# A change to a kernel

A Trainium2 kernel in raw Bass. Each change is traced through the code before it is run; then its result is given, and at the end why.

## The inputs

From the reference program:

~~~python
D_MODEL = 1024
BATCH = 1
SEQ = 256
DEPTH = 2
D_FF = 2816
FFN_HALF = 0.5
DN_HEAD_DIM = 128
DN_HEADS = D_MODEL // 128
DN_WIDTH = DN_HEADS * DN_HEAD_DIM
DN_CONV = 4
DN_CHUNK = 64
SB_HEAD_DIM = 128
SB_HEADS = D_MODEL // 128
SB_WIDTH = SB_HEADS * SB_HEAD_DIM
SB_BLOCK = 128
IN_SIZES = (3 * DN_WIDTH, DN_WIDTH, DN_HEADS, DN_HEADS, SB_WIDTH, SB_WIDTH, SB_WIDTH, D_MODEL, D_MODEL)
N_IN = 4 * DN_WIDTH + 2 * DN_HEADS + 3 * SB_WIDTH + 2 * D_MODEL
RMS_EPS = 1e-6
L2_EPS = 1e-6
HEAD_DIM = 64
MLA_HEADS = 6
MLA_NOPE = 64
MLA_ROPE = 32
MLA_V = 64
MLA_Q_RANK = 256
MLA_KV_RANK = 128
ROPE_THETA = 10000.0
MLA_Q_BLOCK = 128
MOBA_HEADS = 6
MOBA_BLOCK = 256
MOBA_TOPK = 3
MOBA_Q_CHUNK = 32
DIL_PATTERNS = ((128, 1), (512, 4), (2048, 16))
DIL_GROUP_HEADS = 4
DIL_HEADS = DIL_GROUP_HEADS * len(DIL_PATTERNS)
N_ALIBI = DIL_HEADS + MOBA_HEADS
N_BRANCHES = 3
NORM_EPS = 1e-6
NEG_INF = -1e30
MLA_IN = MLA_Q_RANK + MLA_KV_RANK + MLA_ROPE
MLA_OUT = MLA_HEADS * MLA_V
def setup_inputs(seed=0):
    out = dict(first_inputs(seed))
    for name, value in second_inputs(seed + 1).items():
        if name != "x":
            out[name + "_2"] = value
    return out
def setup_inputs(seed=0):
    import zlib
    import numpy as np
    out = dict(_drawn_inputs(seed))
    spreads = {}
    factors = {'ffn1_norm_2': 8.0,
     'mix_norm_2': 8.0,
     'q_norm_2': 8.0,
     'kv_norm_2': 8.0,
     'ffn2_norm_2': 8.0,
     'final_norm_2': 5.171}
    for name, (base, spread) in spreads.items():
        noise = np.random.default_rng([zlib.crc32(name.encode()), seed]).standard_normal(out[name].shape)
        drawn = base * np.exp(spread * noise) if base else spread * noise
        out[name] = jnp.asarray(drawn.astype(out[name].dtype))
    for name, factor in factors.items():
        out[name] = (out[name] * factor).astype(out[name].dtype)
    return out
~~~

## The kernel

This version passes the check below. Parts that the changes do not touch are left out, as marked.

~~~python
from contextlib import ExitStack
import numpy as np
import concourse.bass as bass
from concourse import mybir
F32 = mybir.dt.float32
F32R = mybir.dt.float32r
ACT = mybir.ActivationFunctionType
ALU = mybir.AluOpType
AX = mybir.AxisListType
ds = bass.ds
P = 128
D = 1024
# ... lines 13 to 24 left out
def const_table():
    j = np.arange(P)[:, None]
    i = np.arange(P)[None, :]
    parts = {
# ... lines 29 to 33 left out
        "neg_tri": -1.0 * (j >= i),
        "neg_ones": -np.ones((P, P)),
# ... lines 36 to 51 left out
    at, where = 0, {}
# ... lines 53 to 60 left out
    "q_norm_2", "w_uq_2", "kv_norm_2", "w_ukv_2", "w_br_mla_2", "w_br_moba_2", "w_br_dil_2", "w_out_2",
    "ffn2_norm_2", "ffn2_w_gate_2", "ffn2_w_up_2", "ffn2_w_down_2", "final_norm_2",
]
V_DN_OUT, V_SBQ, V_SBK, V_CONV = 0, 1, 2, 3
ROWS1 = V_CONV + 4 * 24
V_QN, V_KVN = 0, 2
ROWS2 = 3
BY_ROWS = ((0, 0), (0, 1), (1, 0), (1, 1))
BY_HALVES = ((0, 0), (1, 0), (0, 1), (1, 1))
MIX1 = ([("zr", 0), ("zr", 1), ("ba", 4096)] + [("k", 1024 + 256 * i) for i in range(4)] + [("q", 256 * i) for i in range(4)]
# ... lines 71 to 78 stand in the diff
        + [("gtr", (3872 + 1024 * b + 512 * n, h)) for n in range(2) for b in range(3) for h in range(2)])
OUT2 = [("brr", (n, h)) for n in range(2) for h in range(2)] + [("out", 0), ("out", 2), ("out", 4)] + [("out_half", 6), ("out_half", 7)]
def width(kind):
    return {"ba": KC * 16, "mvr": 4 * 416, "ckv": KC * 128, "uq": 2 * 576, "kv": 768, "out_half": D}.get(kind, ITEM)
def copies(kind):
    return {"g0": 2, "g1": 2, "b11": 2, "b21": 2, "mvr": 2, "brr": 2}.get(kind, 1)
START = RING
UNIT_PLAN = (("one", 0), ("one", 1), ("two", 2), ("one", 4), ("two", 5), ("one", 7), ("two", 8), ("one", 10))
ONES = [u for kind, u in UNIT_PLAN if kind == "one"]
TWOS = [u for kind, u in UNIT_PLAN if kind == "two"]
# ... lines 89 to 113 left out
class Phase:
    def __init__(self, base, loads, items, before):
        self.base, self.loads, self.items, self.before = base, list(loads), items, before
        self.slots, self.raws = split_slots(items), raw_slots(items)
    def former(self, j, of):
# ... lines 119 to 123 left out
    def freed(self, j):
        return max(self.base + (self.former(j, split_slots) + 1 + START), 1)
    def raw_freed(self, j):
        i = self.former(j, raw_slots)
        if i >= 0 and self.items[i][0] == "b21":
            u = self.items[i][1]
            i = self.items.index(("t3" if u == TWOS[0] else "b22", u))
# ... lines 131 to 154 left out
def build(nc, a, consts_dram, out_dram):
    where = const_table()[1]
    ncol = max(b for _, b in where.values())
    with ExitStack() as ctx:
        top = [(nc.sbuf_base + 63) // 64 * 64]
        def put(name, shape, dt=F32, at=None):
            here = top[0] if at is None else at
            t = nc.alloc_sbuf_tensor_at(name, [P] + shape, dt, offset=here)
            size = 4 * int(np.prod(shape))
            if at is None:
                top[0] = (here + size + 63) // 64 * 64
            assert here + size <= nc.sbuf_usable_end, (name, here + size, nc.sbuf_usable_end)
            return t
# ... lines 168 to 176 left out
        rstd = put("rstd", [NT])
        eps_col = put("eps_col", [4])
        dta = put("dt_alog", [2, LAYERS, HEADS])
        spare = put("spare", [START + 4])
        warm = put("warm", [1])
        zeros = put("zeros", [P], F32R)
        raw = [put(f"raw{s}", [ITEM]) for s in range(RING)]
        w_hi = [put(f"w_hi{s}", [ITEM], F32R) for s in range(RING)]
        w_lo = [put(f"w_lo{s}", [ITEM], F32R) for s in range(RING)]
        xn_at = top[0]
# ... lines 187 to 192 stand in the diff
        hid_lo = [put(f"hid_lo{u}", [2, T], F32R, at=shared + 10240 + 2048 * u) for u in range(2)]
        vrows = put("vrows", [4, P], at=shared + 14336)
        mix_hi = [put(f"x_mixed{i}_hi", [4, P], F32R, at=shared + 16384 + 2048 * i) for i in range(4)]
        mix_lo = [put(f"x_mixed{i}_lo", [4, P], F32R, at=shared + 24576 + 2048 * i) for i in range(4)]
        p1, p5, u2, u3 = (put(name, [512], at=shared + 32768 + 2048 * i)
                          for i, name in enumerate(("product1", "product5", "sum2", "sum3")))
        b12, b22, t14, t2 = (put(name, [ITEM], at=shared + 40960 + 8192 * i)
                             for i, name in enumerate(("block12", "block22", "sum_t1_t4", "sum_t2")))
        w_hi.append(put("w_hi3", [ITEM], F32R, at=shared + 73728))
        w_lo.append(put("w_lo3", [ITEM], F32R, at=shared + 81920))
# ... lines 203 to 206 left out
        C = {k: consts[:, lo:hi] for k, (lo, hi) in where.items()}
        ident, ones = C["ident"], C["ones"]
        bank = [ctx.enter_context(nc.psum_tensor(f"bank{b}", [P, 512], F32)) for b in range(8)]
        pair = [b[:, :].rearrange("p (c t) -> p c t", c=2) for b in bank]
        def sem(name):
            return ctx.enter_context(nc.semaphore(name))
# ... lines 213 to 230 left out
        s_lo = sem("item_lo")
# ... lines 232 to 234 left out
        s_used = sem("item_used")
# ... lines 236 to 273 left out
        def tok(c):
            return slice(P * c, P * c + P)
# ... lines 276 to 281 left out
        def cols(w, at, n=256):
# ... lines 283 to 285 left out
        def bring(sp, slot, dst, src, free=None):
            sp.lower_val(src.offset * 4)
            if free is not None:
                sp.wait_ge(s_lo, free)
            sp.dma_start(dst, src).then_inc(loaded[slot], 16)
# ... lines 291 to 302 left out
        def split_lo(dve, p, j):
            slot, kind = j % RING, p.items[j][0]
            dve.wait_ge(s_hi, p.base + (j + 1))
            dve.tensor_tensor(in_order(kind, slot, w_lo), as_loaded(kind, slot),
                              in_order(kind, slot, w_hi).bitcast(F32), ALU.subtract).then_inc(s_lo, 1)
        def split_lo_half(dve, p, j, h, done):
            slot, n = j % RING, width(p.items[j][0]) // 2
            s = slice(n * h, n * h + n)
            dve.wait_ge(s_hi, p.base + (j + 1))
            dve.tensor_tensor(w_lo[slot][:, s], raw[slot][:, s], w_hi[slot][:, s].bitcast(F32),
                              ALU.subtract).then_inc(done, 1)
        def product(pe, out, a_hi, a_lo, b_hi, b_lo, start, stop, check=False):
            pe.matmul(out, a_hi, b_hi, start=start, stop=False, skip_group_check=check)
            pe.matmul(out, a_hi, b_lo, start=False, stop=False, skip_group_check=check)
            return pe.matmul(out, a_lo, b_hi, start=False, stop=stop, skip_group_check=check)
# ... lines 318 to 359 left out
        def half(n):
            return slice(512 * n, 512 * n + 512)
        def turned_x(order, c):
            t, n = order[c]
            s = slice(4 * n, 4 * n + 4)
# ... lines 365 to 393 left out
        def first_gain_dve(dve, c):
            t, n = BY_HALVES[c]
            dve.wait_ge(s_xT, c + 1)
            dve.tensor_tensor(b4[2 * t + n], b4[2 * t + n], bc(C["first_gain"][:, 4 * n:4 * n + 4], P),
                              ALU.mult).then_inc(s_x0, 1)
        def low_dve(dve, q, c, order):
            src, hi, lo = turned_x(order, c)
            dve.wait_ge(s_xhi, 4 * q + (c + 1))
            dve.tensor_tensor(lo, src, hi.bitcast(F32), ALU.subtract).then_inc(s_xlo, 1)
        def high_act(act, q, c, order):
            src, hi, _ = turned_x(order, c)
# ... lines 405 to 408 left out
            act.activation(hi, src, ACT.Copy).then_inc(s_xhi, 1)
# ... lines 410 to 416 left out
        def turn_pe(pe, q, c, order):
            t, n = order[c]
            if q:
                pe.wait_ge(s_xg, 4 * (q - 1) + (c + 1))
                src = xg[:, c, :]
            else:
                pe.wait_ge(s_xpart[min(c, 2)], 16)
                src = x[:, t, half(n)]
            for k in range(4):
                mm = pe.transpose(b4[2 * t + n][:, k, :], src[:, P * k:P * k + P], ident)
# ... lines 427 to 449 left out
        def first_ffn_act(act, p):
            def second_item(h, done):
                s = slice(1024 * h, 1024 * h + 1024)
# ... lines 453 to 469 left out
            root_act(act, slice(0, NT))
            act.activation(warm[:, :], eps_col[:, 0:1], ACT.Silu)
        def first_ffn_dve(dve, p, update):
            def low(h, ready, count, done):
                dve.wait_ge(ready, count)
                dve.tensor_tensor(first_rows(w_lo, h), first_rows(raw, h), first_rows(w_hi, h).bitcast(F32),
                                  ALU.subtract).then_inc(done, 1)
            def second_item(h, ready, count, done):
                s = slice(1024 * h, 1024 * h + 1024)
                dve.wait_ge(ready, count)
                dve.tensor_tensor(w_lo[1][:, s], raw[1][:, s], w_hi[1][:, s].bitcast(F32), ALU.subtract).then_inc(done, 1)
# ... lines 481 to 500 left out
        def to_ffn_act(act, q, p):
# ... lines 502 to 509 left out
            root_act(act, slice(0, NT))
# ... lines 511 to 527 left out
        def from_mixer_act(act, q, p):
# ... lines 529 to 540 left out
            root_act(act, slice(0, NT))
        def from_mixer_dve(dve, q, p, update):
# ... lines 543 to 547 left out
            dve.tensor_tensor(first_rows(w_lo, 0), first_rows(raw, 0), first_rows(w_hi, 0).bitcast(F32),
                              ALU.subtract).then_inc(s_late_lo, 1)
# ... lines 550 to 571 left out
            pe.wait_ge(s_gains, 16 * n_gains)
            for b in range(4):
                n = ROWS1 if b < 2 else ROWS2
                mm = pe.transpose(bank[7][:, P * b:P * b + n], vrows[0:n, b, :], ident[0:n, 0:n])
            mm.then_inc(s_vT, 1)
        def vecs_dve(dve):
            dve.wait_ge(s_vT, 1)
            for b in range(4):
                n = ROWS1 if b < 2 else ROWS2
                ins = dve.tensor_copy(vecs[b // 2][:, b % 2, 0:n], bank[7][:, P * b:P * b + n])
# ... lines 582 to 587 stand in the diff
            act.wait_ge(s_x, 4 * q + (c + 1))
            act.activation(squared[:, t, half(n)], x[:, t, half(n)], ACT.Square,
                           accum_out=squares[:, c:c + 1]).then_inc(s_sq, 1)
            act.drain()
        def token_root_act(act, q, t):
            act.wait_ge(s_base, NT * (q // 3) + (t + 1))
            act.activation(root[:, t:t + 1], squares[:, 2 * t + 1:2 * t + 2], ACT.Sqrt, bias=mean_square[:, t:t + 1],
                           scale=1.0 / D).then_inc(s_root, 1)
        def to_mixer_act(act, q, p, high_of_rows):
            split_hi(act, p, 0)
# ... lines 598 to 646 left out
        def ffn_sp(sp, p, q, f, gain_row, gate_w, gate_at, up_w, up_at, down_w):
            if f:
                bring_gain(sp, p, gain_row)
            def block(dst, k, u, free, done, of=s_lo):
                at = dst[:, :].rearrange("p (k s n) -> p k s n", k=4, s=2)
                k = slice(4 * k, 4 * k + 4)
# ... lines 653 to 667 left out
            if f == 0:
                dst = raw[0][:, :].rearrange("p (k s n) -> p k s n", k=4, s=2)
                for k, signal in ((slice(0, 2), s_first), (slice(2, 4), loaded[0])):
# ... lines 671 to 707 left out
        def gate_done(f, u, t):
            return f * UNITS * 2 + HIDE_ORDER.index((u, t)) + 1
        def hide_done(f, u, t):
            return f * UNITS + [v for v, tt in HIDE_ORDER if tt == t].index(u) + 1
# ... lines 712 to 719 left out
        def count(kinds, f, u, kind):
            return len(kinds) * (len(TWOS) * f + TWOS.index(u)) + (kinds.index(kind) + 1)
        def mixed_count(f, i):
            return 4 * f + MIXED.index(i) + 1
        def ffn_pe(pe, p, q, f):
# ... lines 725 to 730 left out
            def bank_free(u, t):
                kind, before = UNIT_PLAN[UNIT_PLAN.index(("one", u)) - 1] if ("one", u) in UNIT_PLAN else ("one", u - 1)
# ... lines 733 to 900 left out
        def third_sum_pool(pool, gate_w, gate_at, up_w, up_at):
            u = TWOS[0]
            at = b12[:, :].rearrange("p (k s n) -> p k s n", k=4, s=2)
            lower = slice(4, 8)
# ... lines 905 to 910 left out
        def ffn_act(act, p, q, f):
            h0 = turned_before(f)
            def hi(kind, u):
                j = FFN_AT[kind, u]
                if kind in LOADED_ALONE:
                    src = {"t1": t14, "t2": t2, "b22": b22, "t3": b12, "t4": t14}[kind]
                    if kind == "b22":
                        act.wait_ge(s_block22, 32 * (len(TWOS) * f + TWOS.index(u) + 1))
# ... lines 919 to 922 left out
                else:
                    src = raw[p.raws[j]]
                    act.wait_ge(loaded[p.raws[j]], p.loaded(j))
                act.wait_ge(s_used, p.freed(j))
                act.activation(w_hi[p.slots[j]][:, :], src[:, :], ACT.Copy).then_inc(s_hi, 1)
            def gate(u, t, src, dst):
                act.activation(dst, src, ACT.Silu, scale=rstd[:, t:t + 1]).then_inc(s_gact, 1)
            def first_gate(u):
                act.wait_ge(s_gu, f * len(ONES) + ONES.index(u) + 1)
# ... lines 932 to 1011 left out
        def ffn_dve(dve, p, q, f):
            h0 = turned_before(f)
            def lo(kind, u):
                j = FFN_AT[kind, u]
                if kind in LOADED_ALONE:
                    src = {"t1": t14, "t2": t2, "b22": b22, "t3": b12, "t4": t14}[kind]
                else:
                    src = raw[p.raws[j]]
                dve.wait_ge(s_hi, p.base + (j + 1))
                dve.tensor_tensor(w_lo[p.slots[j]][:, :], src[:, :], w_hi[p.slots[j]][:, :].bitcast(F32),
                                  ALU.subtract).then_inc(s_lo, 1)
# ... lines 1023 to 1028 left out
            def lo_hidden_rows(t):
                dve.wait_ge(s_hhi, h0 + UNITS + t)
                dve.tensor_tensor(hid_lo[0][:, :, tok(t)], pair[6][:, :, tok(t)], hid_hi[0][:, :, tok(t)].bitcast(F32),
                                  ALU.subtract).then_inc(s_hlo, 1)
            def lo_hidden(u):
                par = u % 2
                dve.wait_ge(s_hhi, h0 + u + 1)
                dve.tensor_tensor(hid_lo[par][:, :, :], pair[6 + par], hid_hi[par][:, :, :].bitcast(F32),
                                  ALU.subtract).then_inc(s_hlo, 1)
            def blocks_loaded(u):
                return 32 * (len(TWOS) * f + TWOS.index(u) + 1)
# ... lines 1040 to 1065 left out
            def mixed_lo(i):
                dve.wait_ge(s_xsumhi, mixed_count(f, i))
                dve.tensor_tensor(mix_lo[i][:, :, :], mixed[i][:, :, :], mix_hi[i][:, :, :].bitcast(F32),
                                  ALU.subtract).then_inc(s_xsumlo, 1)
            def first_ones():
                x21 = p1[:, :].rearrange("p (k t) -> p k t", k=4)
                dve.wait_ge(s_xcopy, f + 1)
                mix(0, b4[3], x21, ALU.subtract)
                mix(2, x21, b4[0], ALU.subtract)
# ... lines 1075 to 1080 left out
                mix(3, mixed[1][:, :, :], b4[1], ALU.subtract)
# ... lines 1082 to 1122 left out
            def two(u):
# ... lines 1124 to 1132 left out
                dve.tensor_tensor(u2[:, :], bank[4][:, :], p1[:, :], ALU.subtract).then_inc(s_outs, 1)
# ... lines 1134 to 1136 left out
                dve.tensor_tensor(u2[:, :], u2[:, :], bank[5][:, :], ALU.subtract).then_inc(s_outs, 1)
                lo("g0", u + 2)
                used("t3", u)
                dve.tensor_tensor(u3[:, :], bank[4][:, :], p1[:, :], ALU.subtract).then_inc(s_outs, 1)
                dve.wait_ge(s_copied, count(COPIES, f, u, "p5"))
                dve.wait_ge(s_outs, count(OUTS, f, u, "u3"))
                dve.tensor_tensor(p5[:, :], u3[:, :], p5[:, :], ALU.subtract).then_inc(s_outs, 1)
                used("t4", u)
                dve.tensor_tensor(u3[:, :], bank[5][:, :], u3[:, :], ALU.subtract).then_inc(s_outs, 1)
# ... lines 1146 to 1216 left out
        outer = put("outer", [32 * 32], at=early + 8192)
        XdT = put("diag_inverse_t", [32, 32], at=early + 8192)
        Ti = put("inv", [NT, HEADS, 64], at=early)
        Ui = put("inv_t", [NT, HEADS, P], at=early + 4096)
        w0 = put("w0", [HEADS, P], at=shared + 57344)
        st1 = put("state1", [HEADS, P], at=shared + 61440)
        coupled = qT[:, :, 0:P]
        w1 = qT[:, :, 0:P]
        o_sq = [put(f"o_sq{c}", [HEADS, P], at=shared + 16384 + 4096 * c) for c in range(NT)]
# ... lines 1226 to 1231 stand in the diff
                        ("lnss", 8), ("ninv", 8), ("negc", 8), ("kend", 8), ("ssk", 8), ("ssq", 8), ("sso", 8),
                        ("rso", 8), ("alog_e", 8), ("egc", 8)):
            small[name] = put("sm_" + name, [2, n], at=small_at)
            small_at += 8 * n
        sb_ss = put("sb_sums", [4], at=small_at)
        sb_root = put("sb_root", [4], at=small_at + 32)
        sb_rn = put("sb_rnorm", [4], at=small_at + 64)
        ba_rows = put("ba_rows", [T], at=small_at + 128)
        ident_r = put("ident_r", [P], F32R, at=small_at + 128 + 1024)
# ... lines 1241 to 1279 left out
        s_oss = sem("o_sums")
        s_oroot = sem("o_root")
        s_on = sem("o_normed")
        s_oat = sem("o_turned")
        s_oalo = sem("oa_lower")
        s_sbsq = sem("sb_squares")
        s_sbss = sem("sb_sums")
        s_sbroot = sem("sb_root")
        s_sbt = sem("sb_turned")
        s_sbr = sem("sb_ready")
# ... lines 1290 to 1295 stand in the diff
        s_obhi = sem("ob_upper")
        s_oblo = sem("ob_lower")
        s_gsig = sem("gate_b_ready")
        s_pair = sem("pair_first_tokens")
        s_afirst = sem("branch_a_first_tokens")
        s_mt = sem("merged_turned")
        s_mg = sem("merged_ready")
        s_mhi = sem("merged_upper")
        s_mlo = sem("merged_lower")
        N1 = len(MIX1)
# ... lines 1306 to 1308 left out
        UNREAD1 = [MIX1.index(("svr", (at, 0))) for at in (6160, 6672)]
        READ_ACT = N1 - 1 - READ_DVE - 12 - len(UNREAD1)
        BY_PAIRS = ("gb", "b", "z", "ga")
        PAIRS = [j for j in range(N1) if KINDS1[j] in BY_PAIRS and MIX1[j][1][1] == 1]
        PAIR0 = PAIRS[0] - 1
        BANK_USERS = [j for j in range(PAIR0) if j - 1 not in UNREAD1]
        K0, BA0, Q0, V0 = (KINDS1.index(k) for k in ("k", "ba", "q", "v"))
        GB0, B0, GA0 = (KINDS1.index(k) for k in ("gb", "b", "ga"))
        SBQ, SBK, Z = ([j for j, k in enumerate(KINDS1) if k == kind] for kind in ("sbq", "sbk", "z"))
        SBV = [j + 1 for j in UNREAD1 for _ in range(2)]
        FIRST_COLUMNS = slice(3072, 3584)
# ... lines 1320 to 1327 left out
        def read_by(j):
# ... lines 1329 to 1332 left out
            return s_read, READ_ACT, sum(KINDS1[i] not in BY_DVE + BY_CONV for i in range(j + 1) if i not in UNREAD1)
        def bank1(j):
            return BANK_USERS.index(j if j in BANK_USERS else j - 1) % 2
        def wait_pair_bank(pe, l, j, t):
            if j > PAIR0:
                wait_read(pe, l, j - 2 + t)
            else:
                former = max(i for i in BANK_USERS if bank1(i) == t)
                wait_read(pe, l, former + (former in UNREAD1))
        def wait_first_tokens(engine, l, j):
            engine.wait_ge(s_pair, l * len(PAIRS) + (PAIRS.index(j) + 1))
        def wait_read(engine, l, j):
            signal, per_layer, count = read_by(j)
            engine.wait_ge(signal, l * per_layer + count)
        def bring_phase(sp, p, parts, before=None):
            for j, (kind, arg) in enumerate(p.items):
# ... lines 1349 to 1351 left out
                for dst, src in parts(kind, arg, raw[j % RING]):
                    bring(sp, j % RING, dst, src, free)
# ... lines 1354 to 1386 left out
        def store_l(sp, l, G):
            sp.wait_ge(s_la, l * 4 + (2 * G + 2))
            g = slice(4 * G, 4 * G + 4)
            sp.dma_start(l_dram.rearrange("p (c h) n -> p c h n", c=NT)[:, :, g, :], Mi[:, :, g, :]).then_inc(s_ld, 16)
        def load_blocks(sp, l):
            sp.wait_ge(s_ld, 32 * l + 32)
            sp.wait_ge(s_qd, l * 2 + 2)
            for b in range(4):
                s = slice(32 * b, 32 * b + 32)
                sp.dma_start(Ed[16 * b:16 * b + 16, :, :],
                             l_dram[s, :, s].rearrange("j s i -> s j i")).then_inc(s_blk, 16)
        def store_inverses(sp, l):
            sp.wait_ge(s_zero, 32)
            sp.wait_ge(s_solve, l * 2 + 1)
            for b in range(3):
                s, x_ = slice(32 * b, 32 * b + 32), slice(16 * b, 16 * b + 16)
# ... lines 1403 to 1405 left out
            for b in range(4):
                s, x_ = slice(32 * b, 32 * b + 32), slice(16 * b, 16 * b + 16)
                sp.dma_start(u_dram[s, :, s].rearrange("j s i -> s j i"), XdT[x_, :, :]).then_inc(s_indt, 16)
        def load_inverses(sp, l):
            sp.wait_ge(s_ind, 48 * l + 48)
            sp.dma_start(Ti[:, :, :, :].rearrange("p c h n -> p (c h) n"), t_dram).then_inc(s_inv, 16)
            sp.wait_ge(s_indt, 64 * l + 64)
            sp.dma_start(Ui[:, :, :, :].rearrange("p c h n -> p (c h) n"), u_dram).then_inc(s_invt, 16)
        def mixer1_pe(pe, pm, po, q, l):
            pe.wait_ge(s_rest, 16 * n_rest)
            first_tokens(pe, pm, q)
            for j in range(2, N1):
                kind, slot = KINDS1[j], j % RING
                if kind == "a":
                    first_branch_a(pe, pm, l)
                    continue
                if j in BANK_USERS:
                    wait_read(pe, l, BANK_USERS[BANK_USERS.index(j) - 2])
                if j == UNREAD1[0]:
                    pe.wait_ge(s_egb, l * 2 + 2)
                    pe.wait_ge(s_dm, l * 4 + 4)
                if j == B0:
                    pe.wait_ge(s_oblo, l * 8 + 8)
                pe.wait_ge(s_lo, pm.base + (j + 1 + START))
                if kind == "ba":
                    mm = features(pe, slot, pair[bank1(j)][0:16, :, :], xn_hi, xn_lo, n=16, m=16)
                elif kind == "svr":
                    by_weight_rows(pe, slot, bank[bank1(j)][:, :], MIX1[j][1][1], 1)
                    mm = by_weight_rows(pe, slot, bank[2][:, :], MIX1[j][1][1], 0)
                elif kind in ("sbq", "sbk"):
                    mm = tokens(pe, slot, pair[bank1(j)], xn_hi, xn_lo)
# ... lines 1437 to 1449 left out
                if 2 <= j - Q0 <= 5:
                    turn_kq_pe(pe, l, 4 + j - Q0 - 2)
                if j == K0:
                    turn_ba_pe(pe, l)
                if j == K0 + 9:
                    delta_gates_pe(pe, l)
                if 0 <= j - SPREAD0 < 4:
                    spread_pe(pe, l, j - SPREAD0)
                if 0 <= j - VTURN0 < 4:
                    turn_v_pe(pe, l, j - VTURN0)
# ... lines 1460 to 1468 stand in the diff
                    if j == SBQ[r] + 1:
                        turn_sb_pe(pe, l, 2 * r)
                    if j == SBK[r] + 1:
                        turn_sb_pe(pe, l, 2 * r + 1)
                if j >= LEVEL0:
                    delta_pe(pe, l, j - LEVEL0)
            return out1_pe(pe, po, l)
        def turn_kq_pe(pe, l, n):
            src = (kT, qT)[n // 4]
# ... lines 1478 to 1481 left out
            for c in range(NT):
                for h in range(2):
                    mm = pe.transpose(b4[KQ_BANK[n % 2]][:, 2 * c + h, :], src[:, 2 * i + h, tok(c)], ident)
# ... lines 1485 to 1490 left out
        def delta_gates_pe(pe, l):
            pe.wait_ge(s_sm_d, l * 3 + 2)
            g = small["graw"][:, :, :]
            pe.matmul(bank[6][:, 0:16], C["triu"], g, start=True, stop=True)
# ... lines 1495 to 1537 left out
        def stick_bank(r, i):
            return bank[(6, 3)[r % 2] + i]
        def stick_scores_pe(pe, l, r):
# ... lines 1541 to 1543 left out
            else:
                pe.wait_ge(s_oblo, l * 8 + (2 * r - 2))
            for i in range(2):
                h, b = 2 * r + i, stick_bank(r, i)
                if l == 0 and r == 0:
                    pe.wait_ge(s_masks, 1)
                pe.matmul(b[:, :].rearrange("p (a n) -> p a n", a=4)[:, 0:3:2, :], ident_r[:, :],
                          over(neg_r[:, :], 2), start=True, stop=False, skip_group_check=True)
                pe.matmul(b[:, 0:256], sk_[:, h, 0:P], sq_[:, h, :], start=False, stop=False, skip_group_check=True)
                pe.matmul(b[:, 256:384], sk_[:, h, P:T], sq_[:, h, P:T], start=False, stop=False,
# ... lines 1554 to 1565 stand in the diff
            for i in range(2):
                h, b, w = 2 * r + i, stick_bank(r, i), sticks[r % 2][:, i, :]
                pe.wait_ge(s_w, l * 8 + (h + 1))
                v = sv[:, :, P * h:P * h + P]
                pe.matmul(b[:, 0:256], v[:, 0, :], w[:, 0:256], start=True, stop=False, skip_group_check=True)
                pe.matmul(b[:, 128:256], v[:, 1, :], w[:, 256:384], start=False, stop=True,
                          skip_group_check=True).then_inc(s_pv, 1)
        def small_blocks(b, m):
            return bank[b][:, :].rearrange("p (c h n) -> p c h n", c=512 // (HEADS * m), h=HEADS)
        def delta_pe(pe, l, step):
# ... lines 1576 to 1680 left out
        def mixer1_act(act, pm, po, q, l):
# ... lines 1682 to 1687 left out
            def take_pair(kind, column, t):
                n = (column - {"gb": 8208, "z": 3072, "ga": 7184}[kind]) // 512
                dst, func = {"gb": (gate_b, ACT.Copy), "z": (zs, ACT.Silu), "ga": (gate_a, ACT.Sigmoid)}[kind]
# ... lines 1691 to 1694 left out
                               ACT.Silu).then_inc(s_silu, 1)
            for j, (kind, arg) in enumerate(pm.items):
                if 3 <= j - K0 <= 6:
                    kq_squares_act(act, l, j - K0 - 3)
                if 3 <= j - Q0 <= 6:
                    kq_squares_act(act, l, 4 + j - Q0 - 3)
                if j == GATES_ACT:
                    delta_gates_act(act, l)
                if j == K0 + 13:
                    delta_decays_act(act, l)
# ... lines 1705 to 1714 stand in the diff
                    delta_act(act, l, j - LEVEL0 - 1)
                if kind in BY_PAIRS:
                    if arg[1]:
                        if kind != "b":
                            wait_first_tokens(act, l, j)
                            take_pair(kind, arg[0], 0)
                        act.wait_ge(s_used, pm.base + (j + 1 + START))
                        if kind != "b":
                            take_pair(kind, arg[0], 1)
                    b = None
# ... lines 1725 to 1727 left out
                if kind in ("k", "q", "v"):
                    i = [x for x in range(N1) if KINDS1[x] in "kqv"].index(j)
# ... lines 1730 to 1737 left out
                elif kind in ("sbq", "sbk"):
                    n = (SBQ if kind == "sbq" else SBK).index(j) * 2 + (kind == "sbk")
# ... lines 1740 to 1744 left out
                elif kind == "svr" and j not in UNREAD1:
                    at = 512 * UNREAD1.index(j - 1)
# ... lines 1747 to 1793 left out
                act.wait_ge(s_qd, l * 2 + 1)
            act.activation(egb[:, :, :], b4[2], ACT.Exp).then_inc(s_egb, 1)
        def stick_logs_act(act, l, r):
            both = sticks[r % 2]
            if r >= 2:
                act.wait_ge(s_pv, l * 8 + (2 * r - 2))
            for i in range(2):
                act.wait_ge(s_z, l * 8 + (2 * r + i + 1))
                act.activation(both[:, i, :], stick_bank(r, i)[:, 0:384], ACT.Abs)
            act.drain()
# ... lines 1804 to 1809 stand in the diff
                act.activation(sticks[r % 2][:, i, :], stick_bank(r, i)[:, 0:384], ACT.Exp).then_inc(s_w, 1)
        def stick_out_act(act, l, r):
            for i in range(2):
                h = 2 * r + i
                act.wait_ge(s_pv, l * 8 + (h + 1))
                act.activation(ob_hi[:, h, :], stick_bank(r, i)[:, 0:256], ACT.Copy).then_inc(s_obhi, 1)
        def delta_act(act, l, step):
            def wait_pe(n):
                act.wait_ge(s_dnp, l * 10 + n)
            def copy(dst, banks, done):
# ... lines 1820 to 1863 left out
        def mixer1_dve(dve, pm, po, q, l):
            dve.wait_ge(s_rest, 16 * n_rest)
            for j, (kind, arg) in enumerate(pm.items):
                if 0 <= j - PRODUCT0 - 1 < 4:
                    l_and_attention_dve(dve, l, j - PRODUCT0 - 1)
                if 3 <= j - K0 <= 6:
                    kq_sums_dve(dve, l, j - K0 - 3)
                if 3 <= j - Q0 <= 6:
                    kq_sums_dve(dve, l, 4 + j - Q0 - 3)
                if j - K0 in (6, 8, 10, 14):
                    delta_gates_dve(dve, l, j - K0)
# ... lines 1875 to 1881 stand in the diff
                    if j == SBK[r] + 2:
                        sb_ready_dve(dve, l, 2 * r + 1)
                for r in range(4):
                    if j == SBK[r] + 3:
                        stick_softplus_dve(dve, l, r)
                if j >= LEVEL0 + 1:
                    delta_dve(dve, l, j - LEVEL0 - 1)
                if j == GATES_ACT:
                    split_lo(dve, pm, j + 2)
                if kind in "kqv":
# ... lines 1892 to 1894 left out
                if kind in ("sbq", "sbk"):
                    n = (SBQ if kind == "sbq" else SBK).index(j) * 2 + (kind == "sbk")
                    sb_sums_dve(dve, l, n)
                if kind == "b" and arg[1]:
                    part_b = half(arg[0] // 512)
                    if j == B0 + 1:
                        dve.wait_ge(s_gsig, l + 1)
                    for t in range(NT):
                        if t == 0:
                            wait_first_tokens(dve, l, j)
                        else:
                            dve.wait_ge(s_used, pm.base + (j + 1 + START))
                        dve.tensor_tensor(gate_b[:, t, part_b], bank[t][:, :], gate_b[:, t, part_b],
# ... lines 1908 to 1913 stand in the diff
                    split_lo(dve, po, j + 3 - N1)
                if kind in ("sbq", "sbk"):
                    sb_scale_dve(dve, l, j, n)
            return out1_dve(dve, pm, po, l)
        def conv_weight(l, i, back, c):
            col = V_CONV + 24 * (3 - back) + (8, 0, 16)[i // 4] + 2 * (i % 4) + c
            return vecs[0][:, l, col:col + 1]
        def conv_dve(dve, l, j):
            i = [x for x in range(N1) if KINDS1[x] in "kqv"].index(j)
            src, acc = pair[bank1(j)], conv_acc[i % 2]
            dve.wait_ge(s_tap, l * 12 + (i + 1))
            for back in range(1, 4):
                for c in range(2):
                    ins = dve.scalar_tensor_tensor(
                        out=acc[:, c, back:T], in0=src[:, c, 0:T - back], scalar=conv_weight(l, i, back, c),
# ... lines 1929 to 1937 left out
        def delta_gates_dve(dve, l, j):
# ... lines 1939 to 1954 left out
            if j == 10:
# ... lines 1956 to 1960 left out
                dve.tensor_tensor(small["kend"][:, :, :], bank[6][:, 16:32].rearrange("p (c h) -> p c h", c=2),
                                  small["key"][:, :, :], ALU.subtract).then_inc(s_sm_d, 1)
# ... lines 1963 to 1965 left out
        def logs_dve(dve, l, p):
# ... lines 1967 to 1970 left out
            for h in range(4):
                ins = dve.scalar_tensor_tensor(out=De[p % 2][:, h, :], in0=b4[2][:, h, :],
                                               scalar=small["key"][:, c, 4 * G + h:4 * G + h + 1], in1=C["decay_mask"],
                                               op0=ALU.subtract, op1=ALU.add)
            ins.then_inc(s_dm, 1)
        def l_and_attention_dve(dve, l, p):
# ... lines 1977 to 1979 left out
            for i in range(2):
                o, h, d = key_products(p, i), slice(4 * G + 2 * i, 4 * G + 2 * i + 2), De[p % 2][:, 2 * i:2 * i + 2, :]
# ... lines 1982 to 2003 left out
            r, is_k = n // 2, n % 2
            dst = (sq_, sk_)[is_k][:, 2 * r:2 * r + 2, :]
            col = (V_SBQ, V_SBK)[is_k]
            dve.wait_ge(s_sbt, l * 8 + (n + 1))
            dve.tensor_scalar(dst, pair[5], vecs[0][:, l, col:col + 1], float(P) ** 0.5 if is_k else 1.0, ALU.mult,
                              ALU.mult).then_inc(s_sbr, 1)
        def stick_softplus_dve(dve, l, r):
            dve.wait_ge(s_ln, l * 4 + (r + 1))
            for i in range(2):
# ... lines 2013 to 2018 stand in the diff
                dve.wait_ge(s_obhi, l * 8 + (h + 1))
                dve.tensor_tensor(ob_lo[:, h, :], stick_bank(r, i)[:, 0:256], ob_hi[:, h, :].bitcast(F32),
                                  ALU.subtract).then_inc(s_oblo, 1)
        def delta_dve(dve, l, step):
            def wait_pe(n):
                dve.wait_ge(s_dnp, l * 10 + n)
            if step == 1:
                wait_pe(L5B)
                out = small_blocks(5, 32)
# ... lines 2028 to 2071 left out
            if step == 11:
                out_gain = vecs[0][:, l, V_DN_OUT:V_DN_OUT + 1]
                for i in range(4):
                    dve.wait_ge(s_oat, l * 2 + (i // 2 + 1))
                    src, s = pair[(6, 7, 2, 3)[i]], slice(2 * i, 2 * i + 2)
                    dve.tensor_scalar(oa_hi[:, s, :], src, out_gain, None, ALU.mult)
                    dve.drain()
                    dve.scalar_tensor_tensor(out=oa_lo[:, s, :], in0=src, scalar=out_gain,
                                             in1=oa_hi[:, s, :].bitcast(F32), op0=ALU.mult,
                                             op1=ALU.subtract).then_inc(s_oalo, 1)
        def out1_dve(dve, pm, po, l):
# ... lines 2083 to 2091 left out
            def merged_lo(n):
                for t in range(NT):
                    dve.wait_ge(s_mhi, l * 4 + (2 * n + t + 1))
                    s = slice(4 * n, 4 * n + 4)
                    dve.tensor_tensor(xn_lo[:, s, tok(t)], b4[4 + 2 * n + t], xn_hi[:, s, tok(t)].bitcast(F32),
                                      ALU.subtract).then_inc(s_mlo, 1)
# ... lines 2098 to 2114 left out
        def mixer1_pool(pool, l):
            for p in range(4):
# ... lines 2117 to 2120 left out
                pool.tensor_tensor(gt[p % 2][:, :, :], over(C["triu"], 4),
# ... lines 2122 to 2128 left out
        def solve_pool(pool, l):
# ... lines 2130 to 2136 left out
            for j in range(31):
# ... lines 2138 to 2143 left out
                ins = pool.tensor_tensor(below, below, t, ALU.subtract)
# ... lines 2145 to 2161 left out
        S = put("scores", [3, 384], at=shared + 79872)
# ... lines 2163 to 2211 left out
        MOB0, CKV, DIL0, UQ, UKV, GATE0 = (KINDS2.index(k) for k in ("mob", "ckv", "dil", "uq", "kv", "gtr"))
        DVR = KINDS2.index("dvr")
        UNREAD2 = (UQ, UKV, DVR)
        READ2 = N2 - len(UNREAD2)
        DVR_COLUMNS = slice(3360, 3872)
# ... lines 2217 to 2220 left out
        def wait_bank2(pe, l, j):
            if j == DVR + 1 or j >= GATE0:
                return
            former = max(i for i in range(j) if bank2(i) == bank2(j) and i not in UNREAD2)
            pe.wait_ge(s2_read, reads2(l, former))
# ... lines 2226 to 2314 left out
        def pair_values_pe(pe, l, p):
# ... lines 2316 to 2319 left out
            for e in range(2):
                pe.matmul(bank[7][64 * e:64 * e + 64, 0:T], v2[:, 0, v[e]:v[e] + 64], PT[:, e, 0:T], start=True,
                          stop=False, skip_group_check=True)
            for e in range(2):
                pe.matmul(bank[7][64 * e:64 * e + 64, P:T], v2[:, 1, v[e]:v[e] + 64], PT[:, e, T:384], start=False,
                          stop=True, skip_group_check=True).then_inc(s_G, 1)
# ... lines 2326 to 2346 left out
        def values_pe(pe, l, n):
            pe.wait_ge(s_L, l * 8 + n // 2)
            pe.wait_ge(s_F, l * 16 + (n + 2))
            for b in range(3):
                for t in range(NT):
                    for e in range(2):
                        v = units[n + e][1][b][2]
                        q = slice(P * t, T)
                        probs = probs_turned(n + e)[:, b, (slice(0, T), slice(T, 384))[t]]
                        mm = pe.matmul(bank[7][64 * e:64 * e + 64, q], v2[:, t, v:v + 64], probs,
                                       start=(b == 0 and t == 0), stop=(b == 2 and t == 1), skip_group_check=True)
# ... lines 2358 to 2364 left out
        def exp_act(act, l, n):
            for c, cut in enumerate((slice(0, P), slice(P, 384))):
# ... lines 2367 to 2390 left out
        def out_lo_dve(dve, l, n):
# ... lines 2392 to 2394 left out
            dve.tensor_tensor(lo[:, i, :], bank[7][:, 0:T], hi[:, i, :].bitcast(F32), ALU.subtract).then_inc(s_L, 1)
        def max_dve(dve, l, n):
# ... lines 2397 to 2400 left out
            for b, (_, _, _, table, slope) in enumerate(heads):
                dve.scalar_tensor_tensor(out=S[:, b0 + b, :], in0=C[table], scalar=float(slope),
                                         in1=bank[3 + b0 + b][:, 0:384], op0=ALU.mult, op1=ALU.add)
            dve.drain()
            for c, cut in enumerate((slice(0, P), slice(P, 384))):
# ... lines 2406 to 2412 left out
        def probs_dve(dve, l, n):
            if n < 12:
                dve.wait_ge(s_C, l * 16 + (n + 1))
                at = slice(2 * (n % 2), 2 * (n % 2) + 2)
                dve.reciprocal(rden[:, at], den[:, at])
                dve.drain()
            for c, cut in enumerate((slice(0, P), slice(P, 384))):
# ... lines 2420 to 2483 left out
        def project2(pe, kind, slot, b, half):
# ... lines 2485 to 2487 left out
            for kc in range(KC):
                if kind == "dv":
                    tk = slice(P * half, P * half + P)
# ... lines 2491 to 2508 left out
        def up_kv_pe(pe, l):
# ... lines 2510 to 2520 left out
            for t in range(NT):
                pe.wait_ge(s_upr, l * 8 + (t + 2))
                w = [x_[slot][:, 0:768].rearrange("p (h n) -> p h n", h=6)[:, :, 64:128] for x_ in (w_hi, w_lo)]
                tk = slice(P * t, P * t + P)
# ... lines 2525 to 2622 left out
        def mixer2_dve(dve, pm, po, q, l):
            for j, (kind, _) in enumerate(MIX2):
# ... lines 2625 to 2657 left out
                if j == CKV + 4:
                    dve.wait_ge(s_lhi, l + 1)
                    dve.tensor_tensor(c_lo[:, :, :], latent[:, :, :], c_hi[:, :, :].bitcast(F32),
                                      ALU.subtract).then_inc(s_llo, 1)
            return out2_dve(dve, po, l)
        HALVES_SWAPPED = [(i + 16) % 32 for i in range(32)]
        def rope_dve(dve, l, i):
# ... lines 2665 to 2668 left out
            m, rot = 1 if i == 0 else 2, slice(64, 96)
# ... lines 2670 to 2672 left out
            dve.tensor_tensor(turned[rot, 0:m, :], turned[rot, 0:m, :], over(C["sin"], m)[rot], ALU.mult)
            dve.tensor_tensor(t, t, over(C["cos"], m)[rot], ALU.mult)
# ... lines 2675 to 2736 left out
        def out2_dve(dve, po, l):
# ... lines 2738 to 2759 left out
            def merged_lo(n):
                for t in range(NT):
                    dve.wait_ge(s2_mhi, l * 4 + (2 * n + t + 1))
                    s = slice(4 * n, 4 * n + 4)
                    dve.tensor_tensor(xn_lo[:, s, tok(t)], b4[TURNED_BANK[n] + t], xn_hi[:, s, tok(t)].bitcast(F32),
                                      ALU.subtract).then_inc(s2_mlo, 1)
# ... lines 2766 to 2804 left out
        def bring_small(sp):
# ... lines 2806 to 2814 left out
            rest = slice(P + KC, where["causal"][0])
# ... lines 2816 to 2923 left out
            last_rstd(1)
            dve.drain()
            dve.scalar_tensor_tensor(out=xg[:, 3, :], in0=x[:, 1, half(1)], scalar=rstd[:, 1:2], in1=gain[:, half(1)],
                                     op0=ALU.mult, op1=ALU.mult).then_inc(s_y, 1)
        @block.gpsimd
        def _(pool):
            third_sum_pool(pool, *ffn_weights[0, 0](0)[0:4])
            pool.wait_ge(s_rest, 16 * n_rest)
            for l in range(LAYERS):
                mixer1_pool(pool, l)
# ... lines 2934 to 2940 stand in the diff
    drams = {n: nc.dram_tensor(n, v.shape, mybir.dt.from_np(v.dtype), kind="ExternalInput").ap()
             for n, v in arrays.items()}
    out = nc.dram_tensor("out_0", (1, T, D), F32, kind="ExternalOutput").ap()
    build(nc, {n: drams[f"in_{n}"] for n in INPUTS}, drams["in_consts"], out)
    return run_bass_kernel_spmd(nc, [arrays], core_ids=[0]).results[0]["out_0"]
~~~

## The check

Each version is built for the chip and then run in the instruction-level simulator with its race detector on. The run must end, and the outputs must be finite and agree with the reference within bounds. A version can fail by a data race, a semaphore race, a deadlock, NaN or inf, wrong values, a read of memory that it has not written, or a refusal by the build. The simulator fills memory that was never written with NaN and refuses most reads of bytes that still belong to an earlier tile. The race detector takes semaphore waits and drains, with what follows from them, as order. Queue order serves between TensorE's matmuls and transposes, except in the row-tile case below; on another engine it does not order a compute instruction's write after an earlier compute instruction's read, whatever the distance. It also counts as data races, when nothing orders them, two engines on one PSUM bank and 32-partition quadrant, reads included; two matmuls from different row tiles of one tiling mode into one bank and quadrant; and two Pool instructions in which different Q7 cores both read or both write the same 16 partitions, the cores being counted from each operand's start partition. A wait on an engine's compute instruction covers its earlier compute instructions. Most reads of SBUF or PSUM bytes last written under another tensor's name are refused, padding included.

## Change 1, to the kernel above

~~~diff
--- before.py
+++ after.py
@@ -71,8 +71,8 @@
         + [("v", 2048 + 256 * i) for i in range(4)]
         + [("sbq", 4112), ("sbk", 5136), ("sbq", 4368), ("sbk", 5392), ("svr", (6160, 0)), ("svr", (6160, 1)),
            ("sbq", 4624), ("sbk", 5648), ("sbq", 4880), ("sbk", 5904), ("svr", (6672, 0)), ("svr", (6672, 1))]
-        + [("gb", (8208 + 512 * n, h)) for n in range(2) for h in range(2)] + [("b", (512 * n, h)) for n in range(2) for h in range(2)]
-        + [("z", (3584, h)) for h in range(2)] + [("ga", (7184 + 512 * n, h)) for n in range(2) for h in range(2)] + [("a", (0, 0))])
+        + [("gb", (8208 + 512 * n, h)) for n in range(2) for h in range(2)] + [("z", (3584, h)) for h in range(2)]
+        + [("b", (512 * n, h)) for n in range(2) for h in range(2)] + [("ga", (7184 + 512 * n, h)) for n in range(2) for h in range(2)] + [("a", (0, 0))])
 OUT1 = [("a", (0, 1)), ("a", (512, 0)), ("a", (512, 1))] + [("out", 0), ("out", 2)] + [("out_half", i) for i in range(4, 8)]
 MIX2 = ([("mvr", 0), ("mvr", 1)] + [("mob", 416 + 256 * i) for i in range(3)] + [("cq", 0), ("ckv", 256)]
         + [("dilx" if i in (1, 4) else "dil", 1568 + 256 * i) for i in range(6)] + [("dv", 3104), ("uq", 0), ("kv", 0), ("dvr", 0), ("dvr", 1)]
@@ -187,6 +187,7 @@
         xn_hi = put("xn_hi", [KC, T], F32R)
         xn_lo = put("xn_lo", [KC, T], F32R)
         shared = top[0]
+        beyond = shared + 94208
         gate_act = put("gate_act", [NT, 256], at=shared)
         hidden = [put(f"hidden{u}", [NT, 256], at=shared + 2048 + 2048 * u) for u in range(2)]
         hid_hi = [put(f"hid_hi{u}", [2, T], F32R, at=shared + 6144 + 2048 * u) for u in range(2)]
@@ -582,6 +583,8 @@
             ins.then_inc(s_vecs, 1)
             dve.wait_ge(s_rest, 16 * n_rest)
             dve.tensor_copy(ident_r[:, :], ident)
+            dve.tensor_copy(tri_r[:, :], C["neg_tri"])
+            dve.tensor_copy(all_r[:, :], C["neg_ones"])
             dve.tensor_copy(neg_r[:, :], C["sb_neg"]).then_inc(s_masks, 1)
         def chunk_square_act(act, q, c):
             t, n = BY_ROWS[c]
@@ -1226,6 +1229,10 @@
         oa_hi = put("oa_hi", [KC, T], F32R, at=shared + 24576)
         oa_lo = put("oa_lo", [KC, T], F32R, at=shared + 32768)
         sticks = [put("stick0", [2, 384], at=gain_at), put("stick1", [2, 384], at=shared + 86016)]
+        soft_hi = put("soft_hi", [2, 384], F32R, at=beyond + 6144)
+        soft_lo = put("soft_lo", [2, 384], F32R, at=beyond + 9216)
+        tri_r = put("neg_tri_r", [P], F32R, at=beyond + 5120)
+        all_r = put("neg_ones_r", [P], F32R, at=beyond + 5632)
         small_at = shared + 89088
         small = {}
         for name, n in (("u", 16), ("absu", 16), ("softp", 16), ("graw", 8), ("gcum", 8), ("key", 8),
@@ -1290,6 +1297,8 @@
         s_z = sem("stick_scores")
         s_ln = sem("stick_logs")
         s_sp = sem("stick_softplus")
+        s_sphi = sem("stick_softplus_hi")
+        s_splo = sem("stick_softplus_lo")
         s_R = sem("stick_sums")
         s_w = sem("stick_weights")
         s_pv = sem("stick_out")
@@ -1460,9 +1469,9 @@
                 if 0 <= j - PRODUCT0 < 4:
                     products_pe(pe, l, j - PRODUCT0)
                 for r in range(4):
+                    if j == SBK[r] + 6:
+                        stick_out_pe(pe, l, r)
                     if j == SBK[r] + 5:
-                        stick_out_pe(pe, l, r)
-                    if j == SBK[r] + 4:
                         stick_sums_pe(pe, l, r)
                     if j == SBK[r] + 2:
                         stick_scores_pe(pe, l, r)
@@ -1554,12 +1563,13 @@
                           skip_group_check=True).then_inc(s_z, 1)
         def stick_sums_pe(pe, l, r):
             for i in range(2):
-                b, w = stick_bank(r, i), sticks[r % 2][:, i, :]
-                pe.wait_ge(s_sp, l * 8 + (2 * r + i + 1))
-                for out, m, src in ((slice(0, 256), "neg_tri", w[:, 0:256]),
-                                    (slice(128, 256), "neg_ones", w[:, 256:384]),
-                                    (slice(256, 384), "neg_tri", w[:, 256:384])):
-                    mm = pe.matmul(b[:, out], C[m], src, start=False, stop=True, skip_group_check=True)
+                b = stick_bank(r, i)
+                if i == 0:
+                    pe.wait_ge(s_splo, l * 4 + (r + 1))
+                for half_ in (soft_hi, soft_lo):
+                    pe.matmul(b[:, 0:384], tri_r[:, :], half_[:, i, :], start=False, stop=True, skip_group_check=True)
+                    mm = pe.matmul(b[:, 128:256], all_r[:, :], half_[:, i, 256:384], start=False, stop=True,
+                                   skip_group_check=True)
                 mm.then_inc(s_R, 1)
         def stick_out_pe(pe, l, r):
             wait_read(pe, l, SBV[r])
@@ -1705,10 +1715,12 @@
                 if j - SPREAD0 - 1 in (1, 3):
                     row_decays_act(act, l, (j - SPREAD0 - 1) // 2)
                 for r in range(4):
+                    if j == SBK[r] + 7:
+                        stick_out_act(act, l, r)
                     if j == SBK[r] + 6:
-                        stick_out_act(act, l, r)
-                    if j == SBK[r] + 5:
                         stick_weights_act(act, l, r)
+                    if j == SBK[r] + 4:
+                        stick_halves_act(act, l, r)
                     if j == SBK[r] + 3:
                         stick_logs_act(act, l, r)
                 if j >= LEVEL0 + 1:
@@ -1804,6 +1816,11 @@
             act.activation(both[:, :, :], both[:, :, :], ACT.Exp, scale=-1.0)
             act.drain()
             act.activation(both[:, :, :], both[:, :, :], ACT.Ln, bias=eps_col[:, 2:3]).then_inc(s_ln, 1)
+        def stick_halves_act(act, l, r):
+            act.wait_ge(s_sp, l * 8 + (2 * r + 2))
+            if l or r:
+                act.wait_ge(s_R, l * 8 + 2 * r)
+            act.activation(soft_hi[:, :, :], sticks[r % 2][:, :, :], ACT.Copy).then_inc(s_sphi, 1)
         def stick_weights_act(act, l, r):
             for i in range(2):
                 act.wait_ge(s_R, l * 8 + (2 * r + i + 1))
@@ -1875,7 +1892,7 @@
                 if 0 <= j - VTURN0 - 1 < 4:
                     rhs_dve(dve, l, j - VTURN0 - 1)
                 for r in range(4):
-                    if j == SBK[r] + 6:
+                    if j == SBK[r] + 7:
                         stick_out_dve(dve, l, r)
                     if j == SBQ[r] + 2:
                         sb_ready_dve(dve, l, 2 * r)
@@ -1908,6 +1925,9 @@
                                           ALU.mult).then_inc(s_readv, 1)
                 if 1 <= j <= LATE and j != GATES_ACT:
                     split_lo(dve, pm, j + 2)
+                for r in range(4):
+                    if j == SBK[r] + 4:
+                        stick_halves_dve(dve, l, r)
                 if LATE <= j < N1 - 3:
                     split_lo(dve, pm, j + 3)
                 elif N1 - 3 <= j < N1 - 1:
@@ -2013,6 +2033,10 @@
                 w = sticks[r % 2][:, i, :]
                 dve.scalar_tensor_tensor(out=w, in0=stick_bank(r, i)[:, 0:384], scalar=0.0, in1=w,
                                          op0=ALU.max, op1=ALU.add).then_inc(s_sp, 1)
+        def stick_halves_dve(dve, l, r):
+            dve.wait_ge(s_sphi, l * 4 + (r + 1))
+            dve.tensor_tensor(soft_lo[:, :, :], sticks[r % 2][:, :, :], soft_hi[:, :, :].bitcast(F32),
+                              ALU.subtract).then_inc(s_splo, 1)
         def stick_out_dve(dve, l, r):
             for i in range(2):
                 h = 2 * r + i
@@ -2934,7 +2958,7 @@
 def kernel(**inputs):
     import concourse.bacc as bacc
     from concourse.bass_utils import run_bass_kernel_spmd
-    nc = bacc.Bacc("TRN2", target_bir_lowering=False, num_devices=1)
+    nc = bacc.Bacc("TRN2", target_bir_lowering=False, num_devices=1, dynamic_dma_scratch_size=4096)
     arrays = {f"in_{n}": np.ascontiguousarray(inputs[n]) for n in INPUTS}
     arrays["in_consts"], where = const_table()
     arrays["in_consts"][:, slice(*where["first_gain"])] = inputs["ffn1_norm"][0].reshape(KC, P).T
~~~

### Trace

1. Hunks in order.
- `MIX1`: the two `z` items move ahead of the four `b` items.
- `beyond = shared + 94208`.
- `vecs_dve`: copies into `tri_r` and `all_r` ahead of the `s_masks` increment.
- New F32R tensors: `tri_r` at beyond+5120, `all_r` at +5632, `soft_hi` at +6144, `soft_lo` at +9216.
- Semaphores `s_sphi`, `s_splo`.
- PE: sums move to SBK+5, out to SBK+6.
- `stick_sums_pe`: waits on `s_splo`, four F32R matmuls per head into `stick_bank(r, i)`.
- ACT: halves at SBK+4, weights at +6 (from +5), out at +7; new `stick_halves_act`.
- DVE: out at +7, halves at +4 after `split_lo(j + 2)`; new `stick_halves_dve`.
- `dynamic_dma_scratch_size=4096`.

2. Indices. zr 0,1; ba 2; k 3–6; q 7–10; v 11–14; sbq 15, sbk 16, sbq 17, sbk 18, svr 19,20, sbq 21, sbk 22, sbq 23, sbk 24, svr 25,26; gb 27–30; now z 31,32; b 33–36; ga 37–40; a 41. So SBK = [16,18,22,24], SBV = [20,20,26,26], B0 = 33 (was 31). The schedule:
- PE scores 18,20,24,26; sums 21,23,27,29; out 22,24,28,30.
- ACT logs 19,21,25,27; halves 20,22,26,28; weights 22,24,28,30; out 23,25,29,31.
- DVE softplus 19,21,25,27; halves 20,22,26,28; out 23,25,29,31.

3. Space. The end is shared+94208+9216+3072 = shared+106496. The new tensors are contiguous: 5120+512 = 5632, +512 = 6144, +3072 = 9216. The scratch shrinks from 16 KiB to 4 KiB, freeing 12288 bytes, which equals the extent above `beyond`. `small_at` = shared+89088; `ident_r` lies about 2.4 KB above it, below beyond+5120. The value of `shared` and any other tenants above shared+94208 are left out. The Pool DMAs are left out and cannot be counted against the 4 KiB ring.

4. `tri_r`, `all_r`. DVE writes them before `neg_r ... then_inc(s_masks, 1)`. PE waits `s_masks` ≥ 1 in the scores of l = 0, r = 0, at j = 18, ahead of the sums at j = 21. A wait on an engine's compute instruction covers its earlier compute instructions, so the first read is ordered.

5. Write of `soft_hi` after PE's read. `s_R` rises twice per r. `act.wait_ge(s_R, l * 8 + 2 * r)`: l=0, r=1 needs 2 (sums 0, both heads); l=1, r=0 needs 8; l=1, r=3 needs 14. Each value marks the end of the previous sums. DVE's earlier read of `soft_hi` precedes `s_splo`, which those sums waited on. `soft_lo` is written after `s_sphi`, which follows the same `s_R` wait. Both buffers are closed by that line.

6. `sticks`. Halves waits `s_sp` ≥ 2r+2, both softplus writes. ACT weights overwrites `sticks[r % 2]` after `s_R` ≥ 2r+i+1, which follows `s_splo`, hence both ACT's and DVE's reads of `sticks`. Counts `s_sphi`, `s_splo` are 4 per layer, matching `l * 4 + (r + 1)`. The removed per-head `s_sp` wait of PE is implied through `s_sphi` → `s_splo`, so DVE's reads of the bank end before the sums write it.

7. Values. The old first and third matmuls applied `neg_tri` to columns 0:256 and 256:384 with outputs in the same columns; one matmul over 0:384 equals them. `neg_ones` keeps out 128:256 from 256:384. hi + lo restores fp32; 0 and −1 are exact. All have `start=False`. Columns 128:256 and 0:128, 256:384 were written by the scores after their `start=True`, so the bits are set and the matmuls add. No `start=True` enters that bank in between unless the delta work does (step 10). N = 384 ≤ 512, both operands F32R.

8. Is there a cycle between scores(r) and out(r−2)? Scores wait `s_oblo` ≥ 2r−2.
- r=2: PE j=24 needs DVE out(0) at DVE j=23, which needs ACT out(0) at j=23, which needs PE out(0) at j=22. Forward.
- r=3: PE at the tail of j=26 needs `s_oblo` ≥ 4 from DVE j=25, which needs ACT out(1) at the top of ACT j=25, which needs PE out(1) at j=24. PE out(1) needs weights(1) at ACT j=24, which needs sums(1) at PE j=23. DVE at the top of j=25 has earlier waited on PE's item 24 at most. Forward.
- In PE j=24 the loop runs r=1 out before r=2 scores. `sb_ready_dve` for SBK[2]+2 = 24 sits at the top of DVE j=24, after out(0) at j=23, and needs `turn_sb_pe` at PE j=23. Forward.

9. Do the halves block the weight pipeline? ACT halves(1) at the top of j=22 waits `s_R` ≥ 2 from the tail of PE j=21. PE item 21 needs the split of item 21, issued at DVE j=19 (`j + 2`) or earlier, and ACT's high part before it. It also needs `wait_read` of two bank users back, items 18 or 20, read before j=22. Sums(0) need DVE halves(0) at j=20, which needs ACT halves(0) at the top of j=20, which needs softplus(0) at DVE j=19. DVE halves(1) at j=22 follows `split_lo(24)`, which waits on ACT's `s_hi` for item 24; where ACT issues that split is left out. PE j=22 needs weights(0), issued in ACT j=22 under r=0, before halves(1) under r=1; weights(0) itself waits `s_R` ≥ 2. Logs(2) at ACT j=25 waits `s_pv` ≥ 2 from PE j=22. Logs(3) at j=27 waits 4 from j=24. Every printed edge points backwards in j.

10. `j == B0`: PE at the top of j=33 waits `s_oblo` ≥ 8, raised at DVE j=31. At the old B0 = 31 this would have met DVE's j=31 top, which is why `b` moved. DVE out(3) needs ACT out(3) at j=31, which needs PE out(3) at j=30. No cycle.

Banks: r odd uses banks 3,4, r even 6,7. Banks 6,7 are now last read at DVE j=29, banks 3,4 at j=31, one step later than before. Does `delta_pe`, run for `j >= LEVEL0`, enter those banks without a wait on `s_oblo`? The printed delta lines use banks 5, 6, 7, 2, 3. `LEVEL0` and the body of `delta_pe` are left out, so the overlap cannot be tested.

11. The reorder of `z`. `wait_pair_bank` calls `wait_read(j - 2 + t)` and `read_by` counts by kind through `KINDS1`, so both follow the new order. `take_pair` derives n from the column: (3584−3072)//512 = 1. `s_gsig` is waited at B0+1 = 34, later than before. `zs` is written two pairs earlier, at ACT j=32, just after ACT out(3). Its address is left out, so an overlap with `sq_`, `sk_` or `sv` is undecided; PE's last reads of these (j=26, j=30) precede item 32, whose `s_pair` ACT waits on.

12. Weighing. No printed line shows a race, a wrong count or a cycle. The riskiest new access is ACT's write of the single `soft_hi` while PE may still read it, closed by `act.wait_ge(s_R, l * 8 + 2 * r)`. The remaining exposure is in unprinted parts: the delta banks against the later stick reads, any other tenants above `beyond`, and the smaller scratch. The forecast is a pass.

Verdict before the run: it passes the check (chance of passing: 66 in 100).

### Result

The version failed with a data race.

~~~text
PsumBankConflict: PSUM bank conflict (core 0): PE WRITE(bank1) and the earlier Activation READ(bank1) both use PSUM bank 1, partitions 0-31, and nothing orders them: the earlier instruction is Activation instruction #211 and engine PE is only synchronized with Activation instructions through #210.
Prior Instruction I-17061 : ACT Activation wait:S[item_used]>=66 out=[dt.float32@sb_v_113_set+1024:[[2048, 128], [1, 512]]] in=[dt.float32@bank1_set:[[512, 128], [1, 512]], 0, 1, 0] func=ActivationFunctionType.Copy 
Current Instruction I-3530 :  PE Matmult wait:S[item_lo]>=68 out=[dt.float32@bank1_set:[[512, 128], [1, 256]]] in=[dt.float32r@w_hi1_67_set:[[2048, 128], [1, 256]], dt.float32r@xn_hi_72_set:[[2048, 128], [1, 128]]] start_tensor_calc=True stop_tensor_calc=False tile_size=(128, 128) tile_position=(0, 0) 
~~~

## Trying a fix

ACT's read of `bank1`, after `item_used` 66, is item 20's copy into `sv`. PE's write, after `item_lo` 68, is item 22: both counts are j + 46, and 22 % 3 gives `w_hi1`. `BANK_USERS` omits 20, because items 19 and 20 fill one bank and ACT reads it only after 20. For 22 the entry two back is therefore 19, and `wait_read` of 19 counts no reader of 20. Previously `stick_out_pe` of r = 0, at the tail of j = 21, waited for `SBV[0]` = 20. Its move to `SBK[r] + 6` = 22 puts that wait behind item 22's matmuls. A repair must wait for item 20's read before those matmuls. `wait_pair_bank` already adds one for a `former` in `UNREAD1`, so only the bank-user wait needs it; the later stick output can stay.

~~~diff
--- before.py
+++ after.py
@@ -1430,5 +1430,6 @@
                     continue
                 if j in BANK_USERS:
-                    wait_read(pe, l, BANK_USERS[BANK_USERS.index(j) - 2])
+                    former = BANK_USERS[BANK_USERS.index(j) - 2]
+                    wait_read(pe, l, former + (former in UNREAD1))
                 if j == UNREAD1[0]:
                     pe.wait_ge(s_egb, l * 2 + 2)
~~~

Item 22 now waits until ACT has read item 20, in both layers; the other bank users keep their counts. ACT's read needs only PE's item 20 and earlier work, and the old kernel waited for it one step before, so no cycle is expected. No space is used. The remaining risk is a second fault behind this one: unprinted delta banks against the later stick reads, `B0` moved to 33, or the addresses above `beyond`. A pass is somewhat more likely than not. Chance of passing: 70 in 100.

The patched version passed the check.

The run confirms that the missing wait was the fault and that nothing else the check sees was hidden behind it; the patched version was not run on a chip. The patch cures it with one wait, which changes the count only for item 22. It gives up only the chance for item 22 to start before item 20 is read. No part of the change is undone, and no other printed wait needs the same mend.

## Why change 1 failed

The rule comes from the message and from the Trainium skill, "PSUM — Partial Sum Buffer", which agree: two engines on one bank and quadrant need a semaphore between them.

Before the change, `wait_read(pe, l, SBV[r])` in `stick_out_pe` ordered the reuse of the bank as a side effect. The main loop's own wait never did.

On a chip the result could be wrong whenever ACT lags: that page reports a collision error and wrong reads (not run).

The trace in hindsight. Step 9 went wrong: "`wait_read` of two bank users back, items 18 or 20". Item 21 waits on item 18, and the main loop's wait never names item 20. The step used this wait only as an edge in a search for cycles, and did not evaluate `BANK_USERS`, `bank1` and `read_by` for item 22.

Step 1 recorded "out to SBK+6" and step 2 computed SBV = [20,20,26,26], but no step noted that `wait_read(pe, l, SBV[r])`, the first line of `stick_out_pe`, moves with the call. That line is printed in the diff; step 9 followed only the wait for the weights. `wait_pair_bank` already carries `former + (former in UNREAD1)`, and the main loop of the failing version lacks it. Comparing the two would have shown the gap.

Steps 8 and 9 tested the moved calls only for cycles. Step 9's "Every printed edge points backwards in j" is overstated, since PE out(0) and weights(0) both sit at j = 22. Step 12's "No printed line shows a race, a wrong count or a cycle" is false: `BANK_USERS`, `bank1`, the main loop's wait and the moved call are printed and show the gap, so the exposure was not only in unprinted parts. `KINDS1`, `BY_DVE`, part of `read_by` and ACT's copy itself are left out; the message supplies that copy.

To carry over. When a call moves later in an engine's stream, list every wait inside it and check which instructions it has now slipped behind, because a wait placed for one purpose may have been the only guard of a PSUM bank's reuse. Evaluate index helpers with skipped items numerically at the skips.
